# A change to a kernel

A Trainium2 kernel in raw Bass. Each change is traced through the code before it is run; then its result is given, and at the end why.

## The inputs

From the reference program:

~~~python
D_MODEL = 1024
BATCH = 1
SEQ = 2048
DEPTH = 1
MEM_LEN = 256
SB_HEADS = 4
SB_HEAD_DIM = 128
SB_WIDTH = SB_HEADS * SB_HEAD_DIM
Q_BLOCK = 128
POOL_WINDOWS = (2, 4, 8, 16)
POOL_GROUPS = 4
POOL_GROUP_DIM = 128
POOL_WIDTH = POOL_GROUPS * POOL_GROUP_DIM
LRU_BLOCKS = 8
LRU_BLOCK_DIM = 64
LRU_WIDTH = LRU_BLOCKS * LRU_BLOCK_DIM
CONV_WIDTH = 4
LRU_C = 8.0
XA_HEADS = 4
XA_HEAD_DIM = 128
XA_WIDTH = XA_HEADS * XA_HEAD_DIM
N_BRANCH = 4
BRANCH_WIDTH = 512
DN_ALPHA = (2 * DEPTH) ** 0.25
DN_BETA = (8 * DEPTH) ** -0.25
LN_EPS = 1e-5
SPLIT_SIZES = (SB_WIDTH, SB_WIDTH, SB_WIDTH, SB_WIDTH, POOL_WIDTH, POOL_WIDTH, LRU_WIDTH, LRU_WIDTH, XA_WIDTH, XA_WIDTH, N_BRANCH * D_MODEL)
IN_WIDTH = 10 * 512 + N_BRANCH * D_MODEL
kernel_name = 'hybrid_stickbreak_pool_rglru_memxattn'
_drawn_inputs = setup_inputs
def setup_inputs(seed: int = 0) -> dict:
    key = jax.random.key(seed)
    ks = jax.random.split(key, 20)
    f32 = jnp.float32
    nrm = lambda k, shape, fan_in, mult=1.0: jax.random.normal(k, shape, f32) * (fan_in ** -0.5) * mult
    x = jax.random.normal(ks[0], (BATCH, SEQ, D_MODEL), f32)
    mem = jax.random.normal(ks[1], (BATCH, MEM_LEN, D_MODEL), f32)
    w_in = nrm(ks[2], (DEPTH, D_MODEL, IN_WIDTH), D_MODEL)
    w_pool = nrm(ks[3], (DEPTH, POOL_GROUPS, POOL_GROUP_DIM, POOL_GROUP_DIM), POOL_GROUP_DIM)
    pool_scale = 1.0 + 0.02 * jax.random.normal(ks[4], (DEPTH, POOL_WIDTH), f32)
    conv_w = nrm(ks[5], (DEPTH, CONV_WIDTH, LRU_WIDTH), CONV_WIDTH)
    conv_b = 0.01 * jax.random.normal(ks[6], (DEPTH, LRU_WIDTH), f32)
    w_rg = nrm(ks[7], (DEPTH, LRU_BLOCKS, LRU_BLOCK_DIM, LRU_BLOCK_DIM), LRU_BLOCK_DIM)
    b_rg = 0.01 * jax.random.normal(ks[8], (DEPTH, LRU_WIDTH), f32)
    w_ig = nrm(ks[9], (DEPTH, LRU_BLOCKS, LRU_BLOCK_DIM, LRU_BLOCK_DIM), LRU_BLOCK_DIM)
    b_ig = 0.01 * jax.random.normal(ks[10], (DEPTH, LRU_WIDTH), f32)
    a_c = jax.random.uniform(ks[11], (DEPTH, LRU_WIDTH), f32, minval=0.9, maxval=0.999)
    sig = a_c ** (1.0 / LRU_C)
    lru_L = jnp.log(sig) - jnp.log1p(-sig)
    w_mem_kv = nrm(ks[12], (DEPTH, D_MODEL, 2 * XA_WIDTH), D_MODEL)
    w_branch = nrm(ks[13], (DEPTH, N_BRANCH, BRANCH_WIDTH, D_MODEL), BRANCH_WIDTH, DN_BETA)
    w_out = nrm(ks[14], (DEPTH, D_MODEL, D_MODEL), D_MODEL, DN_BETA)
    ln_g = 1.0 + 0.02 * jax.random.normal(ks[15], (DEPTH, D_MODEL), f32)
    ln_b = 0.02 * jax.random.normal(ks[16], (DEPTH, D_MODEL), f32)
    return {'x': x, 'mem': mem, 'w_in': w_in, 'w_pool': w_pool, 'pool_scale': pool_scale,
            'conv_w': conv_w, 'conv_b': conv_b, 'w_rg': w_rg, 'b_rg': b_rg, 'w_ig': w_ig, 'b_ig': b_ig,
            'lru_L': lru_L, 'w_mem_kv': w_mem_kv, 'w_branch': w_branch, 'w_out': w_out,
            'ln_g': ln_g, 'ln_b': ln_b}
def setup_inputs(seed=0):
    import zlib
    import numpy as np
    out = dict(_drawn_inputs(seed))
    spreads = {}
    factors = {'mem': 6.048,
     'pool_scale': 200.0,
     'conv_b': 200.0,
     'b_rg': 200.0,
     'b_ig': 200.0,
     'w_mem_kv': 5.701,
     'ln_g': 23.431,
     'ln_b': 23.421,
     'conv_w': 25.984,
     'w_rg': 64.0,
     'w_ig': 37.592,
     'lru_L': 44.536}
    for name, (base, spread) in spreads.items():
        noise = np.random.default_rng([zlib.crc32(name.encode()), seed]).standard_normal(out[name].shape)
        drawn = base * np.exp(spread * noise) if base else spread * noise
        out[name] = __import__('jax').numpy.asarray(drawn.astype(out[name].dtype))
    for name, factor in factors.items():
        out[name] = (out[name] * factor).astype(out[name].dtype)
    return out
~~~

## The kernel

This version passes the check below. Parts that the changes do not touch are left out, as marked.

~~~python
from contextlib import ExitStack
import concourse.bass as bass
from concourse import mybir
F32 = mybir.dt.float32
F32R = mybir.dt.float32r
ALU = mybir.AluOpType
ACT = mybir.ActivationFunctionType
AX_X = mybir.AxisListType.X
P = 128
SEQ = 2048
D = 1024
MEM = 256
HALVES = 2
T = SEQ // HALVES
C = 512
NC = T // C
KD = D // P
HEADS = 4
KB = HEADS
NB = 4
# ... lines 21 to 34 left out
SQUARE = 32
GROUPS = P // SQUARE
# ... lines 37 to 52 left out
HI_ORDER = ((0, 1, 2, 3, 4, 10, 6, 5, 11, 7, 8, 9, 12, 13), (4, 5, 0, 1, 10, 11, 2, 3, 6, 7, 8, 9, 12, 13))
LO_ORDER = ((0, 1, 2, 3, 4, 6, 5, 7, 10, 8, 9, 11, 12, 13), (4, 5, 0, 1, 2, 3, 6, 7, 8, 9, 10, 11, 12, 13))
BLOCKS = C // P
# ... lines 56 to 62 stand in the diff
PROMPT = (4, 5, 8, 9)
def wait_if(engine, semaphore, count):
    if count > 0:
        engine.wait_ge(semaphore, count)
def steps_of(half):
    out = []
    for c in range(NC):
        own = half * NC + c
        for k in range(own, -1, -1):
            for j in range(BLOCKS):
                out.append((c, k, j, C - P * (j + 1) if k == own else 0, k == own, k == 0))
    return out
STEPS = [steps_of(h) for h in range(HALVES)]
NS = [len(s) for s in STEPS]
ENDS = [[max(i for i, step in enumerate(s) if step[0] == c) for c in range(NC)] for s in STEPS]
# ... lines 78 to 86 stand in the diff
    return (half * HEADS + h) * ND + sum(step[4] for step in STEPS[half][:s + 1])
def filling(half, h):
    g0 = half * PAIRS
# ... lines 90 to 94 left out
def with_values(s):
    return s >= TAIL + 2 and s % BLOCKS in (0, BLOCKS - 1)
# ... lines 97 to 110 left out
    for name, first, n in (("head", 0, 0), ("merge", M0, 0), ("pool", POOL0, 1), ("merge", M1, 1), ("lru", LRU0, 2),
                           ("merge", M2, 2), ("xa", XA0, 3), ("merge", M3, 3)):
# ... lines 113 to 115 left out
def build(nc, xt, xrow, memt, w8, w4, wgate, wpool, prm, cst, ln_g, ln_b, out):
    with ExitStack() as ctx:
        base = (nc.sbuf_base + 31) // 32 * 32
        KIB = 1024
        def at(name, kib, shape, dt=F32):
            return nc.alloc_sbuf_tensor_at(name, [P] + shape, dt, offset=base + int(kib * KIB))
        def sem(name):
            return ctx.enter_context(nc.semaphore(name))
        XBH = [at(f"XBH{b}", 8 * PLACE[b], [2, C], F32R) for b in range(NU)]
        XBL = [at(f"XBL{b}", 8 * PLACE[b] + 4, [2, C], F32R) for b in range(NU)]
        XBS = {b: at(f"XBS{b}", 8 * PLACE[b] + 4, [2, C]) for b in range(NU) if b not in PLAIN}
        RAW = [at(f"RAW{p}", 112 + 4 * p, [KD, P]) for p in range(2)]
        WH1, WHS, WH2 = at("WH1", 120, [KD, P], F32R), at("WHS", 124, [2 * KD, P], F32R), at("WH2", 132, [4, P], F32R)
# ... lines 129 to 138 stand in the diff
        IDENT = at("IDENT", RC + 1, [P])
        NEVER = at("NEVER", RC + 1.5, [P])
        COUNT = at("COUNT", RC + 2, [len(WINDOWS), HALO])
        PRM = at("PRM", RC + 2.25, [KB, P_ALL])
        HSTATE = at("HSTATE", RC + 2.40625, [KB])
        LHALO = at("LHALO", RC + 2.46875, [KB, 4])
        PHALO = at("PHALO", RC + 2.53125, [KB, HALO])
        SM = at("SM", RC + 2.78125, [32])
        SM2 = at("SM2", RC + 2.90625, [64])
        STATS = at("STATS", RC + 3.15625, [TB, 12])
        ST = [at(f"ST{i}", R + 4 * i, [T]) for i in range(3)]
        STL = [at(f"STL{i}", R + 4 * i, [T], F32R) for i in range(3)]
        KHT = [at(f"KHT{i}", R + 12 + 4 * i, [T], F32R) for i in range(2)]
        QH = at("QH", R + 20, [T], F32R)
        QL = at("QL", R + 24, [T], F32R)
# ... lines 154 to 165 stand in the diff
        PS = [at(f"PS{i}", R + 32 + 4.0625 * i, [HALO + T]) for i in range(2)]
        PLH = at("PLH", R + 40.125, [T], F32R)
        PLL = at("PLL", R + 44.125, [T], F32R)
        PU = at("PU", R + 48.25, [HALO + T])
        PG = [at(f"PG{i}", R + 52.3125 + 4 * i, [T]) for i in range(2)]
        WPR = at("WPR", R, [HEADS, P])
# ... lines 172 to 183 stand in the diff
        PTH = [at(f"PTH{c}", R + k, [MEM // P, C], F32R) for c, k in enumerate((44, 60.25))]
        PTL = [at(f"PTL{c}", R + k, [MEM // P, C], F32R) for c, k in enumerate((0, 64.25))]
        XQL = at("XQL", R + 48, [T], F32R)
# ... lines 187 to 189 left out
        PB_LAST = [at(f"PBL{c}", R + k, [C // P * MEM]) for c, k in enumerate((32, 52))]
        KM = [at(f"KM{i}", R + 68.25 + i, [MEM], F32R) for i in range(2)]
        VM = [at(f"VM{i}", R + k, [MEM // P, P], F32R) for i, k in enumerate((70.25, 28))]
        WO = [[at(f"WO{i}H", 32 * i, [KD, C], F32R), at(f"WO{i}L", 32 * i + 16, [KD, C], F32R)] for i in range(2)]
        MERGED = at("MERGED", 64, [FT, T])
# ... lines 195 to 215 left out
        def bank(name, n=1):
            return ctx.enter_context(nc.psum_tensor(name, [P, n * C], F32))
        J = [bank(f"J{i}") for i in range(3)]
        ZZ, JX, AO = bank("ZZ", 2), bank("JX"), bank("AO", 2)
        Z0, Z1, ACC, OB = ZZ[:, 0:C], ZZ[:, C:2 * C], AO[:, 0:C], AO[:, C:2 * C]
        ZB, TB_ = [Z0, Z1], [JX, ACC]
        BR = [[Z0, Z1], [ACC, OB]]
        KBANK = [ACC, OB, JX, J[2]]
        ROWS = J + [JX, Z0, Z1, ACC, OB]
# ... lines 225 to 235 left out
        q_kept, k_kept, y_kept = sem("q_kept"), sem("k_kept"), sem("y_kept")
        v_kept = sem("v_kept")
        k_hi, k_lo, q_in, q_hi, q_lo = sem("k_hi"), sem("k_lo"), sem("q_in"), sem("q_hi"), sem("q_lo")
# ... lines 239 to 245 stand in the diff
        b_raw, b_hi, b_lo = [sem(f"b_raw{i}") for i in range(2)], sem("b_hi"), sem("b_lo")
        branch_done, gate_sig, mu_done, merged = sem("branch_done"), sem("gate_sig"), sem("mu_done"), sem("merged")
        m_kept, mb_in, m_back = [sem(f"m_kept{i}") for i in range(2)], [sem(f"mb_in{i}") for i in range(2)], sem("m_back")
# ... lines 249 to 270 left out
        G_END = [first_group(half, HEADS) for half in range(HALVES)]
        def y_count(half, n, h=KB):
            return half * NB * KB * NC + (n * KB + h) * NC
        def f_count(half, n, f=FT):
            return (half * NB + n) * FT + f
        def add_count(half, n, f=FT):
# ... lines 277 to 293 left out
        def by_group(keys):
            return keys.rearrange("p (g b r) -> p b g r", g=GROUPS, b=MEM // P)
        def by_tile(keys):
# ... lines 297 to 304 stand in the diff
            return PR[c][:].rearrange("p t m -> p (t m)").rearrange("p (n b q) -> p n b q", b=MEM // P, q=SQUARE)
        def as_product(tile):
            return tile[:].rearrange("p b (n q) -> p n b q", q=SQUARE)
# ... lines 308 to 325 left out
        def _(sp):
# ... lines 327 to 358 left out
            def load_k(half, h, i):
                n, k = first_group(half, h) + i, STEPS[half][BLOCKS * i][1]
                if i == 0:
                    sp.wait_ge(k_kept, 32 * (half * HEADS + h + 1))
                wait_if(sp, z_done, BLOCKS * (n - 1))
                sp.dma_start(KC[n % 2][:].bitcast(F32), pk_k[h, :, k ^ 1]).then_inc(k_in[n % 2], 16)
            def load_v(half, h, i):
# ... lines 366 to 375 stand in the diff
                head = l < 2 * HEADS
                if i == 1 and l + 1 < PAIRS and g != PAIRS:
# ... lines 378 to 391 left out
            def attention(half, h):
                ns, fill = NS[half], beside(half, h)
                for g, i in fill[:filled(half, h, -1)]:
                    piece(g, i)
                for s in range(ns + TAIL + 1):
                    if s == ns + 1 and h + 1 == HEADS:
                        sp.wait_ge(z_done, S_END[half])
# ... lines 399 to 442 left out
            def order_gates(half, h):
# ... lines 444 to 449 left out
                if h == HEADS - 1:
                    sp.wait_ge(sil, (half * NB + 2) * KB + h)
                lower, upper = slice(0, P // 2), slice(P // 2, P)
                first, second = Y[HEADS - 1][:], XC[(h + 1) % 2][:]
# ... lines 454 to 473 left out
            def move_blocks(half, h):
# ... lines 475 to 478 left out
                for c in range(NC):
                    sp.wait_ge(pb_kept[c], 16 * (hh + 1))
                    rows = pk_t[c].rearrange("(i r) (g x) -> g r i x", i=GROUPS, g=GROUPS)
                    for g in range(GROUPS):
                        to = PR[c][SQUARE * g:SQUARE * (g + 1)].rearrange("p t m -> p (t m)")
                        sp.dma_start(to.rearrange("p (i x) -> p i x", i=GROUPS), rows[g]).then_inc(pt_in[c], 16)
# ... lines 485 to 632 left out
        def _(pe):
# ... lines 634 to 643 left out
            ONE, SUMMED, TWO = (WH1, WL1), (WHS, WLS), (WH2, WL2)
            def piece(g, i, ks=(0, 1)):
# ... lines 646 to 674 left out
                to, w, w0 = ((a, ONE, 0), (c, SUMMED, 0), (d, ONE, 4), (a, SUMMED, 4), (c, SUMMED, 8), (a, SUMMED, 12),
# ... lines 676 to 696 left out
            def memory_all_values(m, ks):
                to = BR[0][m][:].rearrange("p (h d) -> p h d", h=HEADS)
# ... lines 699 to 705 left out
            def scores(half, h, s):
                gs = first_step(half, h) + s
                c, k, j, a, diag, end = STEPS[half][s]
                n = gs // BLOCKS
                if s == 0:
                    pe.wait_ge(q_lo, half * HEADS + h + 1)
                    pe.wait_ge(mk_free, HEADS)
                    pe.wait_ge(mv_free, MEM // P)
                    wait_if(pe, row_free, 2 * TB * half)
# ... lines 715 to 720 stand in the diff
            def turned(half, h, s):
                gs = first_step(half, h) + s
# ... lines 723 to 731 stand in the diff
                n, gp = first_group(half, h) + i // 2, 2 * first_group(half, h) + i
                c, k, j, a, diag, end = STEPS[half][2 * i]
                if diag and j == 0:
                    wait_if(pe, y_f, y_count(half, 0, h) + c)
                pe.wait_ge(wt_lo, 2 * (gp + 1))
                pe.wait_ge(vc_lo, n + 1)
                blocks = j + 2 if diag else BLOCKS
                for b in range(blocks):
                    q = P if diag and b == j + 1 else 0
                    mm = pass3(OB[:, j * P + q:j * P + HALF], (VC[:, BLOCKS - 1 - b, 0, :], VC[:, BLOCKS - 1 - b, 1, :]),
                               (WTH[:, gp % 2, b, q:HALF], WTL[:, gp % 2, b, q:HALF]), diag and j == 0 and b == 0)
                mm.then_inc(pv_done, 1)
            def attention(half, h):
                ns, fill = NS[half], filling(half, h)
                for g, i in fill[:filled(half, h, -1)]:
                    piece(g, i)
                for s in range(ns + TAIL + 1):
                    if s < ns:
                        scores(half, h, s)
                    first = with_values(s) and s < ns + TAIL and s % BLOCKS != 0
                    if first:
                        values(half, h, 2 * ((s - TAIL - 2) // BLOCKS))
                    for k in range(halves_filled(half, h, s - 1), halves_filled(half, h, s)):
# ... lines 755 to 762 stand in the diff
                    pe.wait_ge(b_lo, f_count(half, n, f) + 1)
                    wait_if(pe, mu_done, f_count(half, n, f) - 1)
                    for k in range(KB):
                        if f == 0:
                            pe.wait_ge(y_lo, (half * NB + n) * KB + k + 1)
                        for m, (w, y) in enumerate(((BH, YH), (BH, YL), (BL, YH))):
                            for c in range(NC):
                                mm = nc.tensor.matmul(BR[p][c][:], w[p][:, k, :], y[k][:, c * C:(c + 1) * C],
                                                      start=(k == 0 and m == 0), stop=(k == KB - 1 and m == 2))
# ... lines 772 to 803 left out
            def memory_scores(half, h):
# ... lines 805 to 810 left out
                for c in range(NC):
                    for t in range(C // P):
                        q = slice(c * C + t * P, c * C + (t + 1) * P)
                        to = BR[c][t // 2][:, (t % 2) * MEM:(t % 2 + 1) * MEM]
# ... lines 815 to 827 left out
            for half in range(HALVES):
# ... lines 829 to 850 left out
                def part_of(t, part, ks):
                    to = ROWS[(2 * t + part) % 8]
# ... lines 853 to 897 left out
        def _(act):
# ... lines 899 to 902 left out
            def first_tile(g):
# ... lines 904 to 907 left out
                nc.scalar.copy(WH1[:], RAW[0][:]).then_inc(w_hi, 1)
            def sums_of(g, second):
# ... lines 910 to 912 left out
                nc.scalar.copy(WHS[:, k, :], SR[:, k, :]).then_inc(w_hi, 1)
            def second_tile(g):
                act.wait_ge(w_raw[1], 16 * (g + 1))
                wait_if(act, pr_done, PRODUCTS * g)
                nc.scalar.copy(WH2[:], RAW[1][:, 4:8, :]).then_inc(w_hi, 1)
# ... lines 918 to 922 left out
            def room(g, p):
                kind, n, i = stage_of(g)
                half = g // PAIRS
                if kind == "head":
# ... lines 927 to 931 left out
                    elif i % 2 == 0 and i:
                        act.wait_ge(sil, half * NB * KB + i // 2)
# ... lines 934 to 939 left out
                elif kind == "merge" and n == 0:
                    if i == 0:
                        if half and not p:
                            act.wait_ge(q_kept, 16 * HEADS * (half + 1))
                            act.wait_ge(sil, half * NB * KB + HEADS)
# ... lines 945 to 953 left out
                    else:
                        act.wait_ge(q_kept, 16 * HEADS * (half + 1))
                        act.wait_ge(sil, half * NB * KB + HEADS)
# ... lines 957 to 964 left out
                elif kind == "pool":
# ... lines 966 to 969 left out
                    elif i > 1:
                        act.wait_ge(sil, (half * NB + 1) * KB + i - 1)
                elif kind == "lru":
                    if i == 0:
                        act.wait_ge(branch_done, f_count(half, 1))
                    elif i > 1:
                        if p:
                            act.wait_ge(sil, (half * NB + 2) * KB + i - 1)
# ... lines 978 to 983 left out
                elif i > 1:
                    act.wait_ge(sil, (half * NB + 3) * KB + i - 1)
            def shared(g, p, c, bank, made):
                act.wait_ge(pr_done, PRODUCTS * g + made)
                nc.scalar.copy(dest(g)[p][:, c * C:(c + 1) * C], J[(g + bank) % 2][:]).then_inc(cp_done, 1)
# ... lines 989 to 1012 left out
            def values_hi(half, h, i):
                n = first_group(half, h) + i
                act.wait_ge(v_in, 16 * GROUPS * (n + 1))
# ... lines 1016 to 1022 stand in the diff
                if h >= 2:
                    act.wait_ge(y_kept, 16 * (2 * half + h - 1))
                elif half and h:
                    act.wait_ge(o_ready, TB * half)
                nc.scalar.copy(KHT[h % 2][:], places(half, ST)[1][:]).then_inc(k_hi, 1)
            def pair(g, after={}, first=0):
                for i in range(first, PIECES):
# ... lines 1030 to 1036 left out
            def unit_hi(half, u):
# ... lines 1038 to 1057 left out
                nc.scalar.copy(hi, raw).then_inc(x_hi, 1)
            def keys_of(h):
                act.wait_ge(mk_done, h + 1)
                nc.scalar.copy(by_group(KMA[0][:, h, :]), by_tile(KBANK[h][:, 0:MEM])).then_inc(mk_hi, 1)
# ... lines 1062 to 1081 left out
            for dst, col, n in ((IDENT, C_ID, P), (NEVER, C_NEVER, P)):
                nc.scalar.copy(dst[:], CRAW[:, col:col + n]).then_inc(c_made, 1)
            nc.scalar.copy(COUNT[:].rearrange("p a b -> p (a b)"), CRAW[:, C_CNT:C_ALL]).then_inc(c_made, 1)
# ... lines 1085 to 1087 left out
            def shares(half, h, s):
                gs = first_step(half, h) + s
                c, k, j, a, diag, end = STEPS[half][s]
                act.wait_ge(z_done, gs + 1)
                if diag:
                    act.wait_ge(z_masked, diagonals(half, h, s))
# ... lines 1094 to 1100 stand in the diff
                nc.scalar.activation(SHARE[gs % 2][:, 0:n], ZB[gs % 2][:, 0:n], ACT.Sigmoid).then_inc(share_done, 1)
            def turned_hi(half, h, s):
                gs = first_step(half, h) + s
                c, k, j, a, diag, end = STEPS[half][s]
                n = j + 1 if diag else BLOCKS
                act.wait_ge(wt_done, gs + 1)
                wait_if(act, pv_done, gs // 2 - 1)
                nc.scalar.copy(WTH[:, gs // 2 % 2, 0:n, j % 2 * P:(j % 2 + 1) * P], TB_[gs % 2][:, 0:n * P].rearrange("p (b q) -> p b q", q=P)
                               ).then_inc(wt_hi, 1)
            def load_queries(half, h):
                act.wait_ge(q_kept, 16 * (half * HEADS + h + 1))
                wait_if(act, z_done, first_step(half, h))
# ... lines 1113 to 1122 left out
            def attention(half, h):
                ns, fill = NS[half], beside(half, h)
# ... lines 1125 to 1143 left out
            def split_b(half, n, f):
                act.wait_ge(b_raw[f % 2], 16 * (f_count(half, n, f) // 2 + 1))
                wait_if(act, branch_done, f_count(half, n, f) - 1)
                if f < 2 and n == 0:
                    act.wait_ge(z_done, S_END[half])
                elif f < 2:
                    act.wait_ge(sil, (half * NB + n + 1) * KB)
                    if n == 2:
                        act.wait_ge(l_scan, HEADS * (half + 1))
                nc.scalar.copy(BH[f % 2][:], BRAW[f % 2][:]).then_inc(b_hi, 1)
# ... lines 1154 to 1157 left out
            def split_y(half, n, heads=range(KB)):
                act.wait_ge(y_f, y_count(half, n, 3 if len(heads) < KB and heads[0] == 0 else KB))
# ... lines 1160 to 1165 left out
                for h in heads:
                    nc.scalar.copy(YH[h][:], Y[h][:]).then_inc(y_hi, 1)
            def split_out(half, k):
                act.wait_ge(big_raw[k], 16 * (half + (2 if k < HEADS else 1)))
                act.wait_ge(pr_done, PRODUCTS * PAIRS * (half + 1))
                nc.scalar.copy(WO[k // 4][0][:, :, (k % 4) * P:(k % 4 + 1) * P], OR[k][:]).then_inc(wo_hi, 1)
            def merge(half, n, after={}):
                g0 = half * PAIRS + (M0, M1, M2, M3)[n]
                if n:
                    pair(g0, after)
                if n == 2:
# ... lines 1177 to 1182 stand in the diff
                else:
                    gate(g0, 0)
# ... lines 1185 to 1205 left out
            def pooled(half, h):
# ... lines 1207 to 1209 left out
                nc.scalar.copy(PLH[:], PS[POOL_OUT[h]][:, HALO:]).then_inc(pl_hi, 1)
# ... lines 1211 to 1213 left out
            def pool_weights(half):
                act.wait_ge(pw_in, 16 * (half + 1))
                nc.scalar.copy(WPH[:], WPR[:]).then_inc(pw_hi, 1)
            def pool_silu(half, h):
                silu_of(half, 1, h, half * PAIRS + POOL0 + h, PG[h % 2][:])
            def first_tap(half, h):
                hh, LU = half * HEADS + h, LU_[h % 2]
                act.wait_ge(ad_done, 4 * (half * PAIRS + LRU0 + h) + 2)
                if half:
                    nc.scalar.copy(LU[:, 0:4], LHALO[:, h, :]).then_inc(xc_act, 1)
# ... lines 1224 to 1226 left out
                nc.scalar.copy(LHALO[:, h, :], LU[:, T:T + 4]).then_inc(xc_act, 1)
# ... lines 1228 to 1245 left out
            def decays(half, h):
# ... lines 1247 to 1257 left out
                nc.scalar.activation(LA[:], r, ACT.Exp, scale=nsp, bias=nsp).then_inc(l_act, 1)
# ... lines 1259 to 1282 left out
            def memory_turned(half, h):
                hh = half * HEADS + h
                wait_if(act, xo_done, NC * hh)
                for c in range(NC):
                    act.wait_ge(pt_in[c], 16 * GROUPS * (hh + 1))
                    if h == 0 and c:
                        wait_kept(act, half, 2, 6)
                    nc.scalar.copy(as_product(PTH[c]), as_moved(c)).then_inc(pt_hi, 1)
            def memory_silu(half, h):
                silu_of(half, 3, h, half * PAIRS + XA0 + h, AG[h % 2][:])
            for half in range(HALVES):
# ... lines 1294 to 1300 left out
                else:
# ... lines 1302 to 1306 left out
                    def exponential_of_rates():
                        act.wait_ge(small, 2)
                        table(SET_EXP_TANH)
                        nc.scalar.activation(SM[:, KB:2 * KB], SM[:, 0:KB], ACT.Exp, scale=-1.0).then_inc(exp_l, 1)
# ... lines 1311 to 1339 left out
                def split_rows(t, ks):
# ... lines 1341 to 1346 left out
                    nc.scalar.copy(MH[t % 2][:, ks, :], MERGED[:, ks, t * P:(t + 1) * P]).then_inc(mt_hi, 1)
# ... lines 1348 to 1381 left out
        def _(dve):
# ... lines 1383 to 1388 left out
            def unit_lo(half, u):
# ... lines 1390 to 1399 left out
                V_.tensor_tensor(lo, raw, hi.bitcast(F32), ALU.subtract).then_inc(x_lo, 1)
# ... lines 1401 to 1429 left out
            def turn_values(g):
# ... lines 1431 to 1433 left out
                _, to, v = places(g // PAIRS, ST)
                for c in range(NC):
                    t = slice(c * C, (c + 1) * C)
                    V_.transpose(to[:, t].rearrange("p (q b x) -> p b q x", q=GROUPS, b=BLOCKS),
                                 v[:, t].rearrange("p (b n) -> p b n", b=BLOCKS)).then_inc(v_tr, 1)
# ... lines 1439 to 1445 stand in the diff
                dve.wait_ge(w_hi, 4 * g + 1)
                wait_if(dve, a_lo, g)
                k = slice(parts[0] * 4, parts[-1] * 4 + 4)
                low = V_.tensor_tensor(WL1[:, k, :], RAW[0][:, k, :], WH1[:, k, :].bitcast(F32), ALU.subtract)
                if parts[-1]:
                    low.then_inc(a_lo, 1)
            def rest_of_sums(g, second):
# ... lines 1453 to 1456 left out
                V_.tensor_tensor(WLS[:, k, :], SR[:, k, :], WHS[:, k, :].bitcast(F32), ALU.subtract).then_inc(s_lo, 1)
            def rest_of_second(g):
                dve.wait_ge(w_hi, 4 * g + (4 if sums_first(g) else 3))
                V_.tensor_tensor(WL2[:], RAW[1][:, 4:8, :], WH2[:].bitcast(F32), ALU.subtract).then_inc(t_lo, 1)
# ... lines 1461 to 1486 left out
            def silu(half, n, h, raw):
                dve.wait_ge(sig, (half * NB + n) * KB + h + 1)
                y = Y[h if n else 2 + h % 2][:]
                V_.scalar_tensor_tensor(y, y, 1.0, raw, ALU.add, ALU.mult).then_inc(sil, 1)
            def keys_rest(h):
                dve.wait_ge(mk_hi, h + 1)
                V_.tensor_tensor(by_group(KMA[1][:, h, :]), by_tile(KBANK[h][:, 0:MEM]),
                                 by_group(KMA[0][:, h, :].bitcast(F32)), ALU.subtract).then_inc(mk_free, 1)
            def first_sums(second):
                a11, a12, a21, a22 = RAW[0][:, 0:4], RAW[0][:, 4:8], RAW[1][:, 0:4], RAW[1][:, 4:8]
                if not second:
# ... lines 1498 to 1500 left out
                    V_.tensor_tensor(SR[:, 4:8], SR[:, 0:4], a11, ALU.subtract).then_inc(s_raw, 1)
                    dve.wait_ge(s_raw, 2)
                    V_.tensor_tensor(SR[:, 8:12], a12, SR[:, 4:8], ALU.subtract).then_inc(s_raw, 1)
                else:
                    V_.tensor_tensor(SR[:, 12:16], a11, a21, ALU.subtract).then_inc(s_raw, 1)
# ... lines 1506 to 1532 left out
            def decay_rates():
# ... lines 1534 to 1548 left out
                link(V_.tensor_scalar(PRM[:, :, P_NSPH], PRM[:, :, P_NSP], 0.5, None, ALU.mult))
                link(V_.tensor_scalar(PRM[:, :, P_BR:P_BI + 1], PRM[:, :, P_BR:P_BI + 1], 0.5, None, ALU.mult))
                link(V_.memset(HSTATE[:], 0.0))
            def masked(half, h, s):
                gs = first_step(half, h) + s
                a = STEPS[half][s][3]
                dve.wait_ge(z_done, gs + 1)
                z = ZB[gs % 2][:, 0:P]
                V_.tensor_tensor(z, z, NEVER[:], ALU.add).then_inc(z_masked, 1)
# ... lines 1558 to 1572 stand in the diff
                c, k, j, a, diag, end = STEPS[half][s]
                n, p, q = j + 1 if diag else BLOCKS, gs // 2 % 2, slice(j % 2 * P, (j % 2 + 1) * P)
                if h == 0 and s < 2:
                    wait_if(dve, o_out[1], 16 * 3 * half)
                dve.wait_ge(wt_hi, gs + 1)
                wait_if(dve, pv_done, gs // 2 - 1)
                V_.tensor_tensor(WTL[:, p, 0:n, q], TB_[gs % 2][:, 0:n * P].rearrange("p (b q) -> p b q", q=P),
                                 WTH[:, p, 0:n, q].bitcast(F32), ALU.subtract).then_inc(wt_lo, 1)
            def output(half, h, c):
                dve.wait_ge(pv_done, 2 * (first_group(half, h) + (ENDS[half][c] + 1) // BLOCKS))
                dve.wait_ge(sil, half * NB * KB + h + 1)
                y = Y[2 + h % 2][:, c * C:(c + 1) * C]
                V_.tensor_tensor(y, OB[:], y, ALU.mult).then_inc(y_f, 1)
# ... lines 1586 to 1589 left out
            def attention(half, h):
                ns, fill = NS[half], beside(half, h)
                rest_queries(half, h)
                if h == 0:
                    V_.memset(KEEP[:, :, 0:1], 1.0).then_inc(ones_made, 1)
# ... lines 1595 to 1615 left out
            def gated(half, n, f):
# ... lines 1617 to 1620 left out
                for c in range(NC):
                    s = slice(c * C, (c + 1) * C)
                    to = GT[f % 4][:, s] if n else MB[f % 2][:, s]
                    mm = V_.scalar_tensor_tensor(to, GT[f % 4][:, s], 1.0, BR[f % 2][c][:], ALU.add, ALU.mult)
                mm.then_inc(mu_done, 1)
            def add(half, n, f):
# ... lines 1627 to 1631 left out
                to = MERGED[:, f, :] if n == NB - 1 and f >= KEPT else MB[f % 2][:]
                V_.tensor_tensor(to, MB[f % 2][:], GT[f % 4][:], ALU.add).then_inc(merged, 1)
            def rest_y(half, n, heads=range(KB)):
                for h in heads:
                    dve.wait_ge(y_hi, (half * NB + n) * KB + h + 1)
                    V_.tensor_tensor(YL[h][:], Y[h][:], YH[h][:].bitcast(F32), ALU.subtract).then_inc(y_lo, 1)
# ... lines 1638 to 1672 left out
            def rest_out(half, k):
# ... lines 1674 to 1676 left out
                V_.tensor_tensor(lo, OR[k][:], hi.bitcast(F32), ALU.subtract).then_inc(wo_dve, 1)
# ... lines 1678 to 1692 left out
            def differences(half, h):
# ... lines 1694 to 1698 left out
                V_.scalar_tensor_tensor(dst[:, a:], cur[:, a:], 1.0 / WINDOWS[h], PU[:, a:], ALU.mult,
                                        ALU.subtract).then_inc(pl_f, 1)
            def mixed(half, h):
                dve.wait_ge(mix_done, half * HEADS + h + 1)
                dve.wait_ge(sil, (half * NB + 1) * KB + h + 1)
# ... lines 1704 to 1720 left out
            def variance(half, h):
# ... lines 1722 to 1724 left out
                V_.scalar_tensor_tensor(r, r, 1.0, AO[:], ALU.add, ALU.mult).then_inc(l_var, 1)
            def input_gate(half, h):
# ... lines 1727 to 1729 left out
                V_.scalar_tensor_tensor(LI[h][:], LI[h][:], 1.0, XC[h % 2][:], ALU.add, ALU.mult).then_inc(l_in, 1)
            def recur(half, h):
# ... lines 1732 to 1738 left out
                V_.tensor_copy(HSTATE[:, h:h + 1], LT[:, T - 1:T]).then_inc(l_scan, 1)
                dve.wait_ge(l_scan, hh + 1)
            def recurred(half, h):
                dve.wait_ge(sil, (half * NB + 2) * KB + h + 1)
                for c in range(NC):
                    s = slice(c * C, (c + 1) * C)
                    V_.tensor_tensor(Y[h][:, s], LT[:, s], Y[h][:, s], ALU.mult).then_inc(y_f, 1)
# ... lines 1746 to 1754 left out
            def memory_norm(half, h):
                hh = half * HEADS + h
                for c in range(NC):
# ... lines 1758 to 1760 left out
                    for t in range(C // P):
                        V_.tensor_scalar(PR[c][:, t, :], PR[c][:, t, :], SM[:, m + 12 + t:m + 13 + t], None,
                                         ALU.mult).then_inc(nm_done, 1)
# ... lines 1764 to 1788 left out
            def rest_rows(half, t, ks, count):
# ... lines 1790 to 1792 left out
                V_.tensor_tensor(ML[t][:, ks, :], MERGED[:, ks, t * P:(t + 1) * P], MH[t][:, ks, :].bitcast(F32),
                                 ALU.subtract).then_inc(mt_lod, 1)
            def residual(half, t, part):
# ... lines 1796 to 1798 left out
                V_.scalar_tensor_tensor(RES[t % 3][:, s], RES[t % 3][:, s], ROWS_UP * ALPHA, ROWS[(2 * t + part) % 8][:],
                                        ALU.mult, ALU.add).then_inc(row_free, 1)
# ... lines 1801 to 1820 left out
            for half in range(HALVES):
# ... lines 1822 to 1833 left out
                else:
                    unit_lo(0, 7)
                    unit_lo(0, 10)
                    def memory_values_rest():
                        for m in range(MEM // P):
                            dve.wait_ge(mk_hi, HEADS + m + 1)
                            V_.tensor_tensor(VMA[1][:, :, m, :], BR[0][m][:].rearrange("p (h d) -> p h d", h=HEADS),
                                             VMA[0][:, :, m, :].bitcast(F32), ALU.subtract).then_inc(mv_free, 1)
# ... lines 1842 to 1903 left out
                if half + 1 == HALVES:
# ... lines 1905 to 1927 left out
                    for s in (slice(0, C), slice(C, LAST)):
                        V_.scalar_tensor_tensor(RES[t % 3][:, s], RES[t % 3][:, s], ln[:, L_INV:L_INV + 1], LNB[:, s],
                                                ALU.mult, ALU.add).then_inc(o_ready, 1)
        @block.gpsimd
        def _(pool):
# ... lines 1933 to 1988 left out
            def pair(g, after={}, first=0):
                for i in range(first, PIECES):
# ... lines 1991 to 1993 left out
            def weights(half, h, s):
                gs = first_step(half, h) + s
                c, k, j, a, diag, end = STEPS[half][s]
# ... lines 1997 to 2004 stand in the diff
                for g, i in fill[:filled(half, h, -1)]:
                    piece(g, i)
                for s in range(ns + TAIL + 1):
                    if 1 <= s <= ns:
# ... lines 2009 to 2012 left out
            def rest_b(half, n, f):
# ... lines 2014 to 2016 left out
                G_.tensor_tensor(BL[f % 2][:], BRAW[f % 2][:], BH[f % 2][:].bitcast(F32), ALU.subtract).then_inc(b_lo, 1)
# ... lines 2018 to 2045 left out
            def pooled(half, h):
                pool.wait_ge(pl_hi, half * HEADS + h + 1)
                G_.tensor_tensor(PLL[:], PS[POOL_OUT[h]][:, HALO:], PLH[:].bitcast(F32), ALU.subtract).then_inc(pl_lo, 1)
            def pool_weights(half):
                pool.wait_ge(pw_hi, half + 1)
                G_.tensor_tensor(WPL[:], WPR[:], WPH[:].bitcast(F32), ALU.subtract).then_inc(pw_lo, 1)
            def rest_out(half, k):
# ... lines 2053 to 2055 left out
                G_.tensor_tensor(lo, OR[k][:], hi.bitcast(F32), ALU.subtract).then_inc(wo_pool, 1)
            def rest_rows(half, t):
                pool.wait_ge(mt_hi, half * (TB + 1) + t + 2)
                G_.tensor_tensor(ML[t % 2][:], MERGED[:, :, t * P:(t + 1) * P], MH[t % 2][:].bitcast(F32),
                                 ALU.subtract).then_inc(mt_lop, 1)
# ... lines 2061 to 2064 left out
            for half in range(HALVES):
# ... lines 2066 to 2080 left out
                for t in range(2, TB):
# ... lines 2082 to 2091 left out
                    elif t == 5:
                        pool.wait_ge(w_hi, 4 * (g0 + PAIRS) + 3)
                        G_.tensor_tensor(WL2[:], RAW[1][:, 4:8, :], WH2[:].bitcast(F32), ALU.subtract).then_inc(t_lo, 1)
# ... lines 2095 to 2144 left out
~~~

## The check

Each version is built for the chip and then run in the instruction-level simulator with its race detector on. The run must end, and the outputs must be finite and agree with the reference within bounds. A version can fail by a data race, a semaphore race, a deadlock, NaN or inf, wrong values, a read of memory that it has not written, or a refusal by the build. The simulator fills memory that was never written with NaN and refuses most reads of bytes that still belong to an earlier tile. The race detector takes semaphore waits and drains, with what follows from them, as order. Queue order serves between TensorE's matmuls and transposes, except in the row-tile case below; on another engine it does not order a compute instruction's write after an earlier compute instruction's read, whatever the distance. It also counts as data races, when nothing orders them, two engines on one PSUM bank and 32-partition quadrant, reads included; two matmuls from different row tiles of one tiling mode into one bank and quadrant; and two Pool instructions in which different Q7 cores both read or both write the same 16 partitions, the cores being counted from each operand's start partition. A wait on an engine's compute instruction covers its earlier compute instructions. Most reads of SBUF or PSUM bytes last written under another tensor's name are refused, padding included.

## Change 1, to the kernel above

~~~diff
--- before.py
+++ after.py
@@ -56,7 +56,7 @@
 HALF = C // 2
 KEPT = 4
 LAST, QUARTER = 896, D // 4
-TURN, SPLIT, TAIL = 3, 4, 5
+TURN, SPLIT, TAIL = (2, 2, 2, 3), 4, 5
 SLOTS, SHIFTS = 3, 5
 LEAD = ((4, 4, 4, 4), (4, 2, 2, 2))
 AHEAD, BESIDE = 6, 3
@@ -78,9 +78,13 @@
 ND = NC * BLOCKS
 def first_step(half, h):
     return half * HEADS * NS[0] + h * NS[half]
-def rest_place(half, s):
+def rest_place(half, h, s):
     c, k, j, a, diag, end = STEPS[half][s]
+    if h + 1 == HEADS:
+        return 0
     return SHIFTS - (s - (ENDS[half][c - 1] + 1 if c else 0)) // SLOTS + a
+def slots(h):
+    return BLOCKS if h + 1 == HEADS else SLOTS
 def first_group(half, h):
     return first_step(half, h) // BLOCKS
 def diagonals(half, h, s):
@@ -129,10 +133,10 @@
         WL1, WLS, WL2 = at("WL1", 134, [KD, P], F32R), at("WLS", 138, [2 * KD, P], F32R), at("WL2", 146, [4, P], F32R)
         SR = at("SR", 138, [2 * KD, P])
         R = 148
-        RC = R + 71.25
+        RC = R + 71.3125
         Y = [at(f"Y{h}", R + k, [T]) for h, k in enumerate((20, 24, 12, 16))]
         YL = [at(f"YL{h}", R + k, [T], F32R) for h, k in enumerate((20, 24, 12, 16))]
-        B = R + 48.09375
+        B = R + 48.25
         BRAW = [at(f"BRAW{i}", B + 2 * i, [KB, P]) for i in range(2)]
         BH = [at(f"BH{i}", B + 4 + 2 * i, [KB, P], F32R) for i in range(2)]
         BL = [at(f"BL{i}", B + 8 + 2 * i, [KB, P], F32R) for i in range(2)]
@@ -154,12 +158,13 @@
         QR = at("QR", R + 24, [T])
         SHARE = [at(f"SHARE{i}", R + 28 + 2 * i, [C]) for i in range(2)]
         REST = at("REST", R + 32, [SLOTS, SHIFTS + C + 1])
-        VRAW = at("VRAW", R + 38.09375, [C])
-        WTH = at("WTH", R + 40.09375, [2, BLOCKS, HALF], F32R)
-        KC = [at(f"KC{i}", R + 48.09375 + 4 * i, [2, C], F32R) for i in range(2)]
-        KEEP = at("KEEP", R + 56.09375, [2, C + 2])
-        WTL = at("WTL", R + 60.125, [2, BLOCKS, HALF], F32R)
-        VC = at("VC", R + 68.125, [BLOCKS, 2, P], F32R)
+        REST_LAST = at("RESTL", R + 32, [BLOCKS, C + 2])
+        VRAW, VRAW_LAST = at("VRAW", R + 38.09375, [C]), at("VRAWL", R + 2, [C])
+        WTH = at("WTH", R + 40.25, [2, BLOCKS, HALF], F32R)
+        KC = [at(f"KC{i}", R + 48.25 + 4 * i, [2, C], F32R) for i in range(2)]
+        KEEP = at("KEEP", R + 56.25, [2, C + 1])
+        WTL = at("WTL", R + 60.28125, [2, BLOCKS, HALF], F32R)
+        VC = at("VC", R + 68.28125, [BLOCKS, 2, P], F32R)
         GT = [ST[1], ST[2], ST[0], at("GT3", R + 28, [T])]
         YH = [at(f"YH{h}", R + k, [T], F32R) for h, k in enumerate((40, 32, 36, 44))]
         MB = [at(f"MB{i}", R + 60.25 + 4 * i, [T]) for i in range(2)]
@@ -172,12 +177,12 @@
         WPH = at("WPH", R + 2, [HEADS, P], F32R)
         WPL = at("WPL", R + 28, [HEADS, P], F32R)
         LI_ = [at(f"LI{i}", R + k, [T]) for i, k in enumerate((0, 4, 44.03125))]
-        LR_ = [at(f"LR{i}", R + k, [T]) for i, k in enumerate((28, 8, 52.125))]
+        LR_ = [at(f"LR{i}", R + k, [T]) for i, k in enumerate((28, 8, 52.25))]
         LI, LR = [LI_[i] for i in (0, 1, 0, 2)], [LR_[i] for i in (0, 1, 0, 2)]
         XC = [at(f"XC{i}", R + 32 + 4 * i, [T]) for i in range(2)]
         LU_ = [at(f"LU{i}", R + k, [4 + T]) for i, k in enumerate((48.03125, 40))]
-        LG = [at(f"LG{i}", R + 52.125 + 4 * i, [T]) for i in range(2)]
-        LA, LT = at("LA", R + 60.125, [T]), at("LT", R + 64.125, [T])
+        LG = [at(f"LG{i}", R + 52.25 + 4 * i, [T]) for i in range(2)]
+        LA, LT = at("LA", R + 60.25, [T]), at("LT", R + 64.25, [T])
         WGR = at("WGR", R + 68.25, [P])
         XQH = at("XQH", R + 32, [T], F32R)
         PR = [at(f"PR{c}", R + 36 + 4 * c, [C // P, MEM]) for c in range(NC)]
@@ -239,7 +244,7 @@
         k_in, v_in = [sem(f"k_in{i}") for i in range(2)], sem("v_in")
         y_back = sem("y_back")
         v_tr, vc_hi, vc_lo = sem("v_tr"), sem("vc_hi"), sem("vc_lo")
-        z_done, z_masked, share_done = sem("z_done"), sem("z_masked"), sem("share_done")
+        z_done, z_masked, keep_done, share_done = sem("z_done"), sem("z_masked"), sem("keep_done"), sem("share_done")
         scan_done, w_done, ones_made = sem("scan_done"), sem("w_done"), sem("ones_made")
         wt_done, wt_hi, wt_lo, pv_done = sem("wt_done"), sem("wt_hi"), sem("wt_lo"), sem("pv_done")
         sig, sil, y_f, y_hi, y_lo = sem("sig"), sem("sil"), sem("y_f"), sem("y_hi"), sem("y_lo")
@@ -297,8 +302,12 @@
             return keys.rearrange("p (b g r) -> p b g r", g=GROUPS, b=MEM // P)
         def values_bank(h, c):
             return ACC if c and h + 1 == HEADS else JX
-        def chunk_moved():
-            return VRAW[:].rearrange("p (i b r) -> p b i r", i=GROUPS, b=BLOCKS)
+        def rest_of(half, h, s):
+            return REST_LAST[:, s % BLOCKS] if h + 1 == HEADS else REST[:, (first_step(half, h) + s) % SLOTS]
+        def chunk_of(h):
+            return VRAW_LAST if h + 1 == HEADS else VRAW
+        def chunk_moved(h):
+            return chunk_of(h)[:].rearrange("p (i b r) -> p b i r", i=GROUPS, b=BLOCKS)
         def chunk_part(part):
             return VC[:, :, part, :].rearrange("p b (i r) -> p b i r", i=GROUPS)
         def as_moved(c):
@@ -366,10 +375,12 @@
                 n, k = first_group(half, h) + i, STEPS[half][BLOCKS * i][1]
                 if i == 0:
                     sp.wait_ge(v_kept, 16 * (half * HEADS + h + 1))
+                    if h + 1 == HEADS:
+                        sp.wait_ge(sil, half * NB * KB + HEADS)
                 wait_if(sp, vc_lo, n)
                 for q in range(GROUPS):
                     rows = pk_v[h, :, GROUPS * (k ^ 1) + q].rearrange("(i x) m -> x i m", i=GROUPS)
-                    to = VRAW[SQUARE * q:SQUARE * (q + 1)].rearrange("x (i m) -> x i m", i=GROUPS)
+                    to = chunk_of(h)[SQUARE * q:SQUARE * (q + 1)].rearrange("x (i m) -> x i m", i=GROUPS)
                     sp.dma_start(to, rows).then_inc(v_in, 16)
             def piece(g, i):
                 half, l = g // PAIRS, g % PAIRS
@@ -715,6 +726,7 @@
                 if j == 0:
                     pe.wait_ge(k_in[n % 2], 16 * (n // 2 + 1))
                 wait_if(pe, scan_done, gs - 1)
+                wait_if(pe, share_done, gs - 1)
                 q = slice(c * C + j * P, c * C + (j + 1) * P)
                 pass3(ZB[gs % 2][:, 0:C - a], (QH[:, q], QL[:, q]), (KC[n % 2][:, 0, a:C], KC[n % 2][:, 1, a:C]), True
                       ).then_inc(z_done, 1)
@@ -723,9 +735,9 @@
                 c, k, j, a, diag, end = STEPS[half][s]
                 pe.wait_ge(w_done, gs + 1)
                 wait_if(pe, wt_lo, gs - 1)
-                n, first = C - a, rest_place(half, s)
+                n, first = C - a, rest_place(half, h, s)
                 for b in range(n // P):
-                    w = REST[:, gs % SLOTS, first + n - P * (b + 1):first + n - P * b]
+                    w = rest_of(half, h, s)[:, first + n - P * (b + 1):first + n - P * b]
                     mm = nc.tensor.transpose(TB_[gs % 2][:, b * P:(b + 1) * P], w, IDENT[:])
                 mm.then_inc(wt_done, 1)
             def values(half, h, i):
@@ -755,8 +767,8 @@
                         piece(*fill[k // 2], (k % 2,))
                     if with_values(s) and s < ns + TAIL and not first:
                         values(half, h, 2 * ((s - TAIL - 2) // BLOCKS) + 1)
-                    if 0 <= s - TURN < ns:
-                        turned(half, h, s - TURN)
+                    if 0 <= s - TURN[h] < ns:
+                        turned(half, h, s - TURN[h])
             def branch(half, n, i):
                 for p in range(2):
                     f = 2 * i + p
@@ -1016,7 +1028,7 @@
                 wait_if(act, pv_done, 2 * n)
                 if h == 0 and i == 0:
                     wait_if(act, o_out[1], 16 * 3 * half)
-                nc.scalar.copy(chunk_part(0), chunk_moved()).then_inc(vc_hi, 1)
+                nc.scalar.copy(chunk_part(0), chunk_moved(h)).then_inc(vc_hi, 1)
             def split_keys(g):
                 half, h = g // PAIRS, g % PAIRS // 2
                 act.wait_ge(ad_done, 4 * g)
@@ -1094,7 +1106,7 @@
                 n = C - a
                 wait_if(act, scan_done, gs - 1)
                 nc.scalar.activation(KEEP[:, gs % 2, 1:n + 1], ZB[gs % 2][:, 0:n], ACT.Sigmoid, scale=-1.0
-                                     )
+                                     ).then_inc(keep_done, 1)
                 wait_if(act, w_done, gs - 1)
                 if h == 0 and s < 2:
                     wait_if(act, o_ready, TB * half)
@@ -1177,6 +1189,7 @@
                     hooks = {3: lambda: (table(SET_EXP_TANH), gate(g0, 0), gate(g0, 1)),
                              7: lambda: (split_b(half, n, 0), split_b(half, n, 1), split_y(half, n, (2, 3)))}
                 elif n == 0:
+                    act.wait_ge(vc_lo, G_END[half])
                     hooks = {3: lambda: (split_b(half, n, 0), split_b(half, n, 1)),
                              7: lambda: split_y(half, n),
                              9: lambda: (table(SET_EXP_TANH), gate(g0, 0), gate(g0, 1))}
@@ -1439,7 +1452,7 @@
             def values_lo(half, h, i):
                 n = first_group(half, h) + i
                 dve.wait_ge(vc_hi, n + 1)
-                V_.tensor_tensor(chunk_part(1), chunk_moved(), chunk_part(0).bitcast(F32), ALU.subtract).then_inc(vc_lo, 1)
+                V_.tensor_tensor(chunk_part(1), chunk_moved(h), chunk_part(0).bitcast(F32), ALU.subtract).then_inc(vc_lo, 1)
             def rest_of_first(g, parts=(0, 1)):
                 if g > GLAST:
                     return
@@ -1558,15 +1571,15 @@
             def remainder(half, h, s):
                 gs = first_step(half, h) + s
                 c, k, j, a, diag, end = STEPS[half][s]
-                dve.wait_ge(share_done, gs + 1)
-                n, before = C - a, rest_place(half, s - BLOCKS) + C - STEPS[half][s - BLOCKS][3]
+                dve.wait_ge(keep_done, gs + 1)
+                n, before = C - a, rest_place(half, h, s - BLOCKS) + C - STEPS[half][s - BLOCKS][3]
                 if h == 0 and s < 2:
                     dve.wait_ge(ones_made, half + 1)
-                wait_if(dve, wt_done, gs - SLOTS + 1)
-                first = rest_place(half, s)
-                V_.tensor_tensor_scan(REST[:, gs % SLOTS, first:first + n + 1], KEEP[:, gs % 2, 0:n + 1],
+                wait_if(dve, wt_done, gs - slots(h) + 1 if s >= slots(h) else first_step(half, h))
+                first = rest_place(half, h, s)
+                V_.tensor_tensor_scan(rest_of(half, h, s)[:, first:first + n + 1], KEEP[:, gs % 2, 0:n + 1],
                                       ZB[gs % 2][:, 0:1].broadcast_to([P, n + 1]),
-                                      1.0 if diag else REST[:, (gs - BLOCKS) % SLOTS, before:before + 1], ALU.mult, ALU.bypass
+                                      1.0 if diag else rest_of(half, h, s - BLOCKS)[:, before:before + 1], ALU.mult, ALU.bypass
                                       ).then_inc(scan_done, 1)
             def turned_lo(half, h, s):
                 gs = first_step(half, h) + s
@@ -1997,8 +2010,8 @@
                 n = C - a
                 pool.wait_ge(share_done, gs + 1)
                 pool.wait_ge(scan_done, gs + 1)
-                first = rest_place(half, s)
-                w = REST[:, gs % SLOTS, first:first + n]
+                first = rest_place(half, h, s)
+                w = rest_of(half, h, s)[:, first:first + n]
                 G_.tensor_tensor(w, w, SHARE[gs % 2][:, 0:n], ALU.mult).then_inc(w_done, 1)
             def attention(half, h):
                 ns, fill = NS[half], beside(half, h)
~~~

### Trace

1. The diff, in order.
- `TURN` becomes `(2, 2, 2, 3)`, indexed by head in the TensorE loop.
- `rest_place(half, h, s)` returns 0 for the last head; `slots(h)` gives 4 there, else 3.
- `RC` moves from R+71.25 to R+71.3125, `B` from R+48.09375 to R+48.25.
- `REST_LAST` (R+32) and `VRAW_LAST` (R+2) are new; `WTH`, `KC`, `KEEP`, `WTL`, `VC` move; `KEEP` rows shrink from C+2 to C+1.
- `LR_[2]`, `LG`, `LA`, `LT` move by 0.125 KiB.
- Semaphore `keep_done` is new.
- Helpers `rest_of`, `chunk_of`, `chunk_moved(h)` select tensors by head.
- `load_v` waits `sil` for head 3 and targets `chunk_of(h)`.
- `scores` gains `wait_if(pe, share_done, gs - 1)`.
- `turned` reads `rest_of`; the loop uses `TURN[h]`.
- `values_hi` and `values_lo` read the chunk by head.
- The `KEEP` activation increments `keep_done`.
- ACT's `merge(half, 0)` waits `vc_lo` at `G_END[half]`.
- `remainder` waits `keep_done` instead of `share_done`, with a new `wt_done` count and a new destination.
- `weights` multiplies in `rest_of`.

2. Layout, in KiB from R.
- `REST` is 3×518×4 = 6216 bytes, 32 to 38.07. `REST_LAST` is 4×514×4 = 8224 bytes, 32 to 40.03125.
- `WTH` is 40.25 to 48.25, `KC` 48.25 to 56.25. `KEEP` is 2×513×4 = 4104 bytes, 56.25 to 60.2578.
- `WTL` is 60.28125 to 68.28125, `VC` 68.28125 to 72.28125. `IDENT` starts at 72.3125, beyond `VC`.
- Top: `STATS` starts at RC+3.15625 and takes 384 bytes, so it ends at R+74.84375, which is 228192 bytes from `base`. 224 KiB is 229376, leaving 1184 for `base` against 1248 before. `nc.sbuf_base` is not printed; the growth is 64 bytes.
- `LG` is 52.25 to 60.25, `LA` to 64.25, `LT` to 68.25, where `WGR` starts. These neighbours fit.

3. Does `KEEP` still hold a full step? n = 512 writes 1:513 and the scan reads 0:513; the row has 513 elements. In `REST_LAST`, the scan writes 0:513 of 514.

4. Does the last head's carry survive? Step 4 takes slot 0, whose total from step 0 stands at `before = 0 + C - a`. Step 0 has a = 384, n = 128, `before` = 128. Pool's product writes only 0:128, so element 128 keeps the total, under the name `REST_LAST`. Scan 4 then overwrites the slot after `wt_done` reaches gs−3, which covers transpose gs−4. The next diagonal group starts with 1.0. The carry is right.

5. Can `REST_LAST` slot 3 (38.02 to 40.03) overwrite `VRAW` (38.09 to 40.09) while head 2 still reads it? At head 3, s < 4, the wait is `wt_done` at `first_step`, which head 2 reaches in TensorE loop s = ns+1. Its last group's `vc_lo` wait comes in `values` at s = ns+3, so that count alone does not cover the read. However, TensorE issues `scores(half, 3, 0)` after those values. The chain vc_lo, then `z_done`, then ACT's `keep_done`, then DVE's `wait_ge(keep_done, gs + 1)` orders the write behind both `VRAW` reads.

6. Is `VRAW_LAST` (R+2 to R+4, inside `ST[0]`) free? Its load waits `v_kept` and `sil` at half·16+4, then `vc_lo` at n. After it, `GT[2]` is `ST[0]`; ACT waits `vc_lo` at `G_END` on entering merge 0. The lines placing head 3's silu relative to `values_hi` and defining `places` are left out, so nothing adverse can be concluded there.

7. Does turning one step earlier stall? TensorE loop s issues `scores(s)`, then `turned(s-2)`.
- First trip: at s = 2, `turned(0)` waits `w_done` 1, which needs scan 0 and share 0, both from scores 0.
- Middle: at s = 6, `turned(4)` waits `wt_lo` at gs−1 for gs = 4, thus 3, meaning rest parts 0 to 2, all turned by loop 4.
- Last: `turned(ns-1)` falls in loop ns+1, inside `ns + TAIL + 1`.
- For head 3, remainder 4 needs `turned(0)`, issued in loop 3.

No cycle appears in the printed lines; DVE's own loop is left out.

8. Now the exchange of `share_done` for `keep_done`. ACT in `shares` issues two reads of one bank:
`nc.scalar.activation(KEEP[:, gs % 2, 1:n + 1], ZB[gs % 2][:, 0:n], ... ).then_inc(keep_done, 1)`
`nc.scalar.activation(SHARE[gs % 2][:, 0:n], ZB[gs % 2][:, 0:n], ACT.Sigmoid).then_inc(share_done, 1)`
DVE's scan after `wait_ge(keep_done, gs + 1)` has as second tensor operand
`ZB[gs % 2][:, 0:1].broadcast_to([P, n + 1])`.
`ALU.bypass` makes its value irrelevant, yet the operand is an access pattern in PSUM that the instruction streams. Do the scan and the `SHARE` activation meet on one bank?

9. With gs = 0: scores 0 fills `Z0`; `masked` adds `NEVER`; ACT waits `z_masked`, writes `KEEP`, and raises `keep_done` to 1. DVE may start its scan, reading `Z0` on all 128 partitions. ACT goes on: `wait_if(act, w_done, -1)` is no wait, and `o_ready` at half 0 is none, so it reads `Z0[:, 0:128]` for `SHARE[0]`. DVE has no wait on `share_done` 1, and ACT has no wait on `scan_done` 1. The two reads are unordered either way.

10. Does a later wait order them? For gs = 5 ACT waits `scan_done` 4 and `w_done` 4, covering scans 0 to 3 only. TensorE's added `share_done` wait at gs−1 protects the bank from overwriting two steps later, but does not separate the two readers. `wt_done` in `remainder` concerns older steps. Pool waits both `share_done` and `scan_done`, but after the fact. The first printed wait covering both is downstream of both. Previously `wait_ge(share_done, gs + 1)` put ACT's second read before the scan; that order went with the removed line.

11. The Trainium skill's page on PSUM says two different engines touching the same bank and 32-partition quadrant collide, ScalarE reading beside VectorE reading included. `ZB[gs % 2]` is exactly one bank (`Z0` or `Z1`), and both operands span all four quadrants. The conflict recurs in every head.

12. Do the other swaps break anything? `scores` overwriting `ZB` has `scan_done` and `share_done` at gs−1, so both readers of gs−2 are finished. `KEEP` reuse by ACT waits `scan_done` gs−1. Pool's product waits share and scan. These close.

13. Weighing: space, the carry, `VRAW` reuse and the turning order hold as far as the printed lines reach. Only the unordered ACT and DVE reads of bank `ZB[gs % 2]` are left, present from gs = 0 and independent of left-out code. Numerically the bypassed operand would not disturb values in the simulator, so the race detector is expected to report first, as a PSUM bank conflict.

Verdict before the run: it fails with a data race (chance of passing: 6 in 100).

### Result

The version failed with a data race.

~~~text
PsumBankConflict: PSUM bank conflict (core 0): DVE READ(ZZ) and the earlier Activation READ(ZZ) both use PSUM bank 3, partitions 0-31, and nothing orders them: the earlier instruction is Activation instruction #54 and engine DVE is only synchronized with Activation instructions through #53.
Prior Instruction I-14697 : ACT Activation out=[dt.float32@SHARE0_129_set:[[512, 128], [1, 128]]] in=[dt.float32@ZZ_set:[[1024, 128], [1, 128]], 0, 1, 0] func=ActivationFunctionType.Sigmoid  update:S[share_done]++1
Current Instruction I-18951 : DVE TensorScalarPtr wait:S[ones_made]>=1 out=[dt.float32@REST_131_set+389:[[1554, 128], [1, 129]]] in=[dt.float32@KEEP_138_set:[[1026, 128], [1, 129]], 1, dt.float32@ZZ_set:[[1024, 128], [0, 129]]] op0=AluOpType.mult reverse0=False op1=AluOpType.bypass reverse1=False apply_transpose=False is_tensor_scalar_addr=False is_scalar_tensor_tensor=True is_tensor_tensor_scan=True negate_second_output=False  update:S[scan_done]++1
~~~

## Trying a fix

Steps 8 to 11 found this fault: ACT's `SHARE0` Sigmoid, Activation instruction #54, and DVE's scan both read ZZ in bank 3. DVE knows Activation only through #53, the `KEEP` read that raises `keep_done`. The scan's bypassed operand should leave PSUM.

~~~diff
--- before.py
+++ after.py
@@ -1579,5 +1579,5 @@
                 first = rest_place(half, h, s)
                 V_.tensor_tensor_scan(rest_of(half, h, s)[:, first:first + n + 1], KEEP[:, gs % 2, 0:n + 1],
-                                      ZB[gs % 2][:, 0:1].broadcast_to([P, n + 1]),
+                                      KEEP[:, gs % 2, 0:1].broadcast_to([P, n + 1]),
                                       1.0 if diag else rest_of(half, h, s - BLOCKS)[:, before:before + 1], ALU.mult, ALU.bypass
                                       ).then_inc(scan_done, 1)
~~~

The scan then has no PSUM operand, so it may overlap the `SHARE` read, and the early `keep_done` start stays. Column 0 of `KEEP` holds 1.0 and is already read by the first operand, under the same `ones_made` wait and the same `scan_done` protection; both inputs start at partition 0. `ALU.bypass` keeps the values, and no space or count changes. The remaining risk is a fault hidden behind this one, in the moved layout or left-out loops. Chance of passing: 77 in 100.

The patched version passed the check.

The pass confirms that the scan needs no PSUM operand: `KEEP` column 0 supplies a discarded value. This cures the fault, adds no order and keeps the early `keep_done` start; the patched version was not run on a chip. The scan now has two SBUF tensor inputs, so it can contend with Pool's SBUF reads, as the Trainium skill's page on SBUF says. `scores` still waits `scan_done`, which the `ZB` bank no longer needs.

## Why change 1 failed

The message's rule is that two engines on one bank and 32-partition quadrant conflict when nothing orders them, reads included. A discarded operand is still a read. Before the change, DVE's wait on `share_done` at gs + 1 put the scan behind both ACT reads.

A chip would be harmed if the reads overlap (not run): the Trainium skill's page on PSUM reports error 1004 and mostly wrong data for colliding readers, and the `SHARE` values are used by Pool.

The trace in hindsight. The forecast before the run was right. Steps 8 to 11 decided it, and the message confirms their pair at gs = 0.

One detail in step 4 is too wide: "Step 4 takes slot 0, whose total from step 0 stands at" holds in half 1 only. In half 0, own = 0 gives c = 0 four steps, so step 4 is diagonal and starts from 1.0; the first carry there is step 8 from step 4.

Step 2's "384 bytes" for `STATS` rests on `TB` = 8, which is not printed. Step 6 left `VRAW_LAST` open and step 7 the DVE loop. The patched version keeps `VRAW_LAST`, `REST_LAST`, `TURN` and the layout and passes, which settles those doubts for the check.

TensorE's added `share_done` wait is needed in the patched version: a scan that follows only `keep_done` does not show that the `SHARE` read of its step has finished.

To carry over. When a consumer's wait moves to an earlier instruction of the same producer, list every operand of the consumer, including one that `ALU.bypass` discards, and check it against the producer's accesses that the new wait no longer covers. In PSUM, any access by another engine to the same bank and 32-partition quadrant conflicts if nothing else orders the two, reads included. In SBUF, look for the same bytes with a write on either side.
